# A change to a kernel

A Trainium2 kernel in raw Bass for eight cores. Each change is traced through the code before it is run; then its result is given, and at the end why.

## The inputs

From the reference program:

~~~python
D_MODEL = 1024
BATCH = 16
SEQ = 2048
DEPTH = 1
DEC_BATCH = 8
DEC_SEQ = 2048
PAST_LEN = 128
N_HEADS = 8
HEAD_DIM = 64
V_HEAD_DIM = 2 * HEAD_DIM
QK_WIDTH = 2 * N_HEADS * HEAD_DIM
V_WIDTH = N_HEADS * V_HEAD_DIM
N_FOURIER_GROUPS = 4
FOURIER_GROUP = 128
FOURIER_WIDTH = N_FOURIER_GROUPS * FOURIER_GROUP
IN_WIDTH = 2 * QK_WIDTH + V_WIDTH + FOURIER_WIDTH
N_BRANCHES = 2
D_FF = 4 * D_MODEL
ROPE_THETA = 10000.0
Q_BLOCK = 128
EPS = 1e-6
LAMBDA_STD = 0.1
kernel_name = "gated_diffattn_fnet_encoder"
def setup_inputs(seed: int = 0) -> dict:
    key = jax.random.key(seed)
    ks = jax.random.split(key, 20)
    f32 = jnp.float32
    def nrm(k, shape, scale):
        return jax.random.normal(k, shape, f32) * scale
    def gain(k, shape):
        return 1.0 + 0.02 * jax.random.normal(k, shape, f32)
    L = DEPTH
    return {
        "x_prompt": jax.random.normal(ks[0], (BATCH, SEQ, D_MODEL), f32),
        "x_sample": jax.random.normal(ks[1], (DEC_BATCH, DEC_SEQ, D_MODEL), f32),
        "g_mix": gain(ks[2], (L, D_MODEL)),
        "w_in": nrm(ks[3], (L, D_MODEL, IN_WIDTH), D_MODEL ** -0.5),
        "g_q": gain(ks[4], (L, HEAD_DIM)),
        "g_k": gain(ks[5], (L, HEAD_DIM)),
        "lam_q1": nrm(ks[6], (L, HEAD_DIM), LAMBDA_STD),
        "lam_k1": nrm(ks[7], (L, HEAD_DIM), LAMBDA_STD),
        "lam_q2": nrm(ks[8], (L, HEAD_DIM), LAMBDA_STD),
        "lam_k2": nrm(ks[9], (L, HEAD_DIM), LAMBDA_STD),
        "g_sub": gain(ks[10], (L, V_HEAD_DIM)),
        "w_attn_br": nrm(ks[11], (L, V_WIDTH, D_MODEL), V_WIDTH ** -0.5),
        "w_four_br": nrm(ks[12], (L, FOURIER_WIDTH, D_MODEL), FOURIER_WIDTH ** -0.5),
        "w_gate": nrm(ks[13], (L, D_MODEL, N_BRANCHES * D_MODEL), D_MODEL ** -0.5),
        "b_gate": nrm(ks[14], (L, N_BRANCHES * D_MODEL), 0.02),
        "w_out": nrm(ks[15], (L, D_MODEL, D_MODEL), D_MODEL ** -0.5),
        "g_mlp": gain(ks[16], (L, D_MODEL)),
        "w_up": nrm(ks[17], (L, D_MODEL, D_FF), D_MODEL ** -0.5),
        "w_down": nrm(ks[18], (L, D_FF, D_MODEL), D_FF ** -0.5),
    }
~~~

## The kernel

This version passes the check below. Parts that the changes do not touch are left out, as marked.

~~~python
import math
from contextlib import ExitStack
import numpy as np
import ml_dtypes
import concourse.bass as bass
import concourse.mybir as mybir
from concourse.bass_utils import run_bass_kernel_spmd
F32 = mybir.dt.float32
BF16 = mybir.dt.bfloat16
AF = mybir.ActivationFunctionType
ALU = mybir.AluOpType
AX = mybir.AxisListType
N_CORES = 8
SEQ = 2048
DM = 1024
NSEQ_CORE = 3
NT = SEQ // 128
NTC = SEQ // 512
EPS = 1e-6
LAMBDA_INIT = 0.8 - 0.6 * math.exp(-0.3 * 0)
ENGS = ("pe", "act", "dve", "pool", "sp")
EMBED_WAIT = True
class Instr:
    __slots__ = ("eng", "fn", "deps", "is_dma", "sem", "target", "signal")
    def __init__(self, eng, fn, is_dma=False):
        self.eng = eng
        self.fn = fn
        self.deps = []
        self.is_dma = is_dma
        self.sem = None
        self.target = 0
        self.signal = False
class Prog:
    def __init__(self, nc, stack):
        self.nc = nc
        self.stack = stack
        self.streams = {e: [] for e in ENGS}
        self.writer = {}
        self.readers = {}
        self.eng_sem = {}
        for e in ("pe", "act", "dve", "pool"):
            self.eng_sem[e] = stack.enter_context(nc.semaphore("ms_" + e))
        self.dma_sems = {}
# ... lines 44 to 59 left out
    def op(self, eng, fn, reads=(), writes=()):
        ins = Instr(eng, fn)
        self._track(ins, reads, writes)
        self.streams[eng].append(ins)
        return ins
    def dma(self, eng, fn, slot, reads=(), writes=()):
        ins = Instr(eng, fn, is_dma=True)
        if slot not in self.dma_sems:
            sem = self.stack.enter_context(self.nc.semaphore("dq%d" % len(self.dma_sems)))
            self.dma_sems[slot] = [sem, 0]
        ent = self.dma_sems[slot]
        ent[1] += 16
        ins.sem, ins.target = ent[0], ent[1]
        self._track(ins, reads, writes)
        self.streams[eng].append(ins)
        return ins
    @staticmethod
    def _needed(ins, dep, kind):
        if dep.is_dma:
            return True
        if dep.eng == ins.eng and not ins.is_dma:
            return ins.eng != "pe"
        return True
# ... lines 83 to 128 left out
CELL = 256
NPAIR = 14
O_P = 0
O_OB, O_SQ, O_RS = 28672, 29696, 30208
O_MIX = 31232
O_X1 = 35328
O_HB2 = (43520, 44544)
O_FRC = 43520
O_RL = 43520
O_H2T = 45568
O_QD = (49664, 50176)
O_KD = (50688, 52736)
O_V = (54784, 56832)
O_UT = 58880
O_OT = (75264, 79360)
O_LH, O_L1, O_L2, O_C, O_E = 83456, 84480, 85504, 86528, 87552
NRING = 4
O_RING = 88064
OVN = O_RING + NRING * 4096
P_HT, P_U, P_PREP = 0, 16384, 26624
P_X = (34816, 36864, 38912)
P_HB = (40960, 41984)
P_FR = 34816
P_QK = (43008, 45056)
P_T0, P_T1 = 43008, 50688
P_TB = 83456
P_COS, P_SIN = 54784, 75264
LAG = 2
GATE_AT = 150
NSLOT = 166
def ovc(lo, n):
    return [("ov", c) for c in range(lo // CELL, (lo + n + CELL - 1) // CELL)]
def build_program(nseq, debug=False):
    nc = bass.Bass("TRN2", target_bir_lowering=False)
    def din(name, shape, dt):
        return nc.dram_tensor(name, list(shape), dt, kind="ExternalInput").ap()
    def dscr(name, shape, dt):
        return nc.dram_tensor(name, list(shape), dt, kind="Internal").ap()
    x_d = din("x", [nseq * SEQ, DM], F32)
# ... lines 168 to 180 left out
    y_d = nc.dram_tensor("y", [nseq * SEQ, DM], F32, kind="ExternalOutput").ap()
# ... lines 182 to 185 left out
    wb_fo = dscr("wb_fo", [128, 4096], BF16)
# ... lines 187 to 193 left out
    fr_d = dscr("fr_s", [2, 128, 4, SEQ], BF16)
    with ExitStack() as st:
        P = Prog(nc, st)
        def sb(name, shape, dt):
            return st.enter_context(nc.sbuf_tensor("sb_" + name, list(shape), dt))
        pall = st.enter_context(nc.psum_tensor("pall", [128, 8, 512], F32))
# ... lines 200 to 202 left out
        sm = sb("sm", [128, 32], F32)
# ... lines 204 to 209 left out
        epsc = sm[:, 0:1]
# ... lines 211 to 213 left out
        def ovb(lo, n):
            return ov[:, lo:lo + n]
        def ovf(lo, n):
            return ov[:, lo:lo + n].bitcast(F32)
        def bank(i):
            return pall[:, i, :]
        def bres(i):
            return ("bank", i)
        def MM(out, lhsT, rhs, start, stop, reads, writes, tp=None):
            if tp is None:
                P.op("pe", lambda e: e.matmul(out, lhsT=lhsT, rhs=rhs, start=start, stop=stop), reads, writes)
            else:
                P.op("pe", lambda e: e.matmul(out, lhsT=lhsT, rhs=rhs, start=start, stop=stop, tile_position=tp), reads, writes)
        def TR(out, in_, reads, writes):
            P.op("pe", lambda e: e.transpose(out, in_, ident), reads + ["cmat"], writes)
        def ACT(out, in_, func, reads, writes, bias=None, scale=None, accum_out=None):
            kw = {}
            if bias is not None:
                kw["bias"] = bias
            if scale is not None:
                kw["scale"] = scale
            if accum_out is not None:
                kw["accum_out"] = accum_out
            P.op("act", lambda e: e.activation(out=out, in_=in_, func=func, **kw), reads, writes)
        def TT(out, in0, in1, op, reads, writes, eng="dve"):
            P.op(eng, lambda e: e.tensor_tensor(out=out, in0=in0, in1=in1, op=op), reads, writes)
        def STT(out, in0, scalar, in1, op0, op1, reads, writes, eng="dve"):
            P.op(eng, lambda e: e.scalar_tensor_tensor(out=out, in0=in0, scalar=scalar, in1=in1, op0=op0, op1=op1), reads, writes)
        def TS1(out, in0, scalar1, op0, reads, writes, eng="dve"):
            P.op(eng, lambda e: e.tensor_scalar(out=out, in0=in0, scalar1=scalar1, scalar2=None, op0=op0), reads, writes)
        def TS2(out, in0, scalar1, scalar2, op0, op1, reads, writes, eng="dve"):
            P.op(eng, lambda e: e.tensor_scalar(out=out, in0=in0, scalar1=scalar1, scalar2=scalar2, op0=op0, op1=op1), reads, writes)
        def CP(out, in_, reads, writes, eng="dve"):
            if eng == "act":
                ACT(out, in_, AF.Copy, reads, writes)
            else:
                P.op(eng, lambda e: e.tensor_copy(out=out, in_=in_), reads, writes)
        def RCP(out, in_, reads, writes):
            P.op("dve", lambda e: e.reciprocal(out=out, in_=in_), reads, writes)
        def DMA(q, out, in_, slot, reads, writes):
            P.dma(q, lambda e: e.dma_start(out=out, in_=in_), slot, reads=reads, writes=writes)
        DMA("sp", cmat[:], cmat_d, "c0", [], ["cmat"])
        DMA("sp", vecs[:], vecs_d, "c1", [], ["vecs"])
        DMA("sp", lams[:], lams_d, "c2", [], ["lams"])
        DMA("sp", nyq[:], nyq_d, "c4", [], ["nyq"])
        w_in_r = w_in_d.rearrange("(k p) n -> p k n", p=128)
        w_gate_r = w_gate_d.rearrange("(k p) n -> p k n", p=128)
        w_attn_r = w_attn_d.rearrange("(k p) n -> p k n", p=128)
        w_four_r = w_four_d.rearrange("(k p) n -> p k n", p=128)
        w_out_r = w_out_d.rearrange("(k p) n -> p k n", p=128)
        w_up_r = w_up_d.rearrange("(k p) n -> p k n", p=128)
        w_down_r = w_down_d.rearrange("(f p) n -> p f n", p=128)
        ncv = [0]
        def conv(dst, src, res, late=None):
            sl = ("cv", ncv[0])
            ncv[0] += 1
            fn = lambda: DMA("pool", dst, src, sl, [], [res])
            if late is None:
                fn()
            else:
                late.append(fn)
        late_list = []
        def conv_qk(n, after):
            hp, w = n // 2, n % 2
            d = wb_qk[hp].rearrange("p (w k n) -> p w k n", w=2, k=8)
            DMA("pool", d[:, w], w_in_r[:, :, w * 1024 + hp * 256:w * 1024 + (hp + 1) * 256], ("cvq", n), after, [("wqk", hp, w)])
        for jp in range(4):
            d = wb_g[jp].rearrange("p (w k n) -> p w k n", w=2, k=8)
            for w in range(2):
                conv(d[:, w], w_gate_r[:, :, w * 1024 + jp * 256:w * 1024 + (jp + 1) * 256], ("wg", jp, w), late_list)
        for ch in range(2):
            conv(wb_at[ch].rearrange("p (k n) -> p k n", k=8), w_attn_r[:, :, ch * 512:(ch + 1) * 512], ("wat", ch), late_list)
        conv(wb_fo.rearrange("p (k n) -> p k n", k=4), w_four_r, ("wfo",), late_list)
        for ch in range(2):
            conv(wb_out[ch].rearrange("p (k n) -> p k n", k=8), w_out_r[:, :, ch * 512:(ch + 1) * 512], ("wout", ch), late_list)
        for fg in range(8):
            conv(wb_up[fg].rearrange("p (k n) -> p k n", k=8), w_up_r[:, :, fg * 512:(fg + 1) * 512], ("wup", fg), late_list)
        for ch in range(2):
            for o in range(4):
                conv(wb_down[ch * 4 + o].rearrange("p (f n) -> p f n", f=8), w_down_r[:, o * 8:(o + 1) * 8, ch * 512:(ch + 1) * 512],
                     ("wdown", ch * 4 + o), late_list)
        for c, c0 in ((0, 2048), (2, 3072), (1, 2560)):
            conv(wb_vf[c].rearrange("p (k n) -> p k n", k=8), w_in_r[:, :, c0:c0 + 512], ("wvf", c), late_list)
        P.op("dve", lambda e: e.memset(epsc, EPS), [], ["sm_eps"])
        P.op("dve", lambda e: e.memset(lneps, math.log(EPS)), [], ["sm_lneps"])
        lt = ovf(0, 256)
        TT(lt[:, 0:64], lams[:, 0, :], lams[:, 1, :], ALU.mult, ["lams"], ovc(0, 256))
        TT(lt[:, 64:128], lams[:, 2, :], lams[:, 3, :], ALU.mult, ["lams"], ovc(0, 256))
        P.op("dve", lambda e: e.reduce_sum(out=sm[:, 4:5], in_=lt[:, 0:64], axis=AX.X), ovc(0, 256), ["sm_l0"])
        P.op("dve", lambda e: e.reduce_sum(out=sm[:, 5:6], in_=lt[:, 64:128], axis=AX.X), ovc(0, 256), ["sm_l1"])
        ACT(sm[:, 6:8], sm[:, 4:6], AF.Exp, ["sm_l0", "sm_l1"], ["sm_e"])
        TT(sm[:, 8:9], sm[:, 7:8], sm[:, 6:7], ALU.subtract, ["sm_e"], ["sm_d"])
        P.op("dve", lambda e: e.tensor_scalar_add(out=neglam, in0=sm[:, 8:9], scalar1=-LAMBDA_INIT), ["sm_d"], ["neglam"])
        P.op("dve", lambda e: e.tensor_scalar_mul(out=gsub8, in0=gsub, scalar1=1.0 - LAMBDA_INIT), ["vecs"], ["gsub8"])
        gm_bc = gm.unsqueeze(2).to_broadcast([128, 8, 128])
        gmlp_bc = gmlp.unsqueeze(2).to_broadcast([128, 8, 128])
        def rms_rstd(ss_col, rs_col, reads, tagw):
            ACT(sm[:, rs_col:rs_col + 1], sm[:, ss_col:ss_col + 1], AF.Ln, reads + ["sm_eps"], [tagw + "ln"], bias=epsc, scale=1.0 / DM)
            ACT(sm[:, rs_col:rs_col + 1], sm[:, rs_col:rs_col + 1], AF.Exp, [tagw + "ln"], [tagw], scale=-0.5)
        cur = [0]
        events = {}
        def at(slot, fn):
            assert slot >= cur[0], (slot, cur[0])
            events.setdefault(slot, []).append(fn)
        wlist = []
        windex = {}
        wrel = {}
        wnext = [0]
        def wadd(key, src, ncols, reads, q, view=None):
            windex[key] = len(wlist)
            wlist.append((src, ncols, reads, q, view))
        def wchunk_fill(s, qc):
            for ch in range(2):
                wadd((s, qc, "at", ch), wb_at[ch], 4096, [("wat", ch)], "sp")
            wadd((s, qc, "fo"), wb_fo, 4096, [("wfo",)], "sp")
            for ch in range(2):
                wadd((s, qc, "out", ch), wb_out[ch], 4096, [("wout", ch)], "sp")
            for fg in range(8):
                wadd((s, qc, "up", fg), wb_up[fg], 4096, [("wup", fg)], "sp")
            for i in range(8):
                wadd((s, qc, "down", i), wb_down[i], 4096, [("wdown", i)], "sp")
        for s in range(nseq):
            for c in (0, 2, 1):
                wadd((s, "vf", c), wb_vf[c], 4096, [("wvf", c)], "sp")
            wadd((s, "dft"), dft_d[1], 4096, [], "sp")
            for hp in range(4):
                wadd((s, "qk", hp), wb_qk[hp], 4096, [("wqk", hp, 0), ("wqk", hp, 1)], "sp")
            for qc in range(NTC):
                if qc > 0:
                    wchunk_fill(s, qc - 1)
                elif s > 0:
                    wchunk_fill(s - 1, NTC - 1)
                for jp in range(4):
                    wadd((s, qc, "g", jp), wb_g[jp], 4096, [("wg", jp, 0), ("wg", jp, 1)], "sp")
        wchunk_fill(nseq - 1, NTC - 1)
        def wissue(i):
            src, ncols, reads, q, view = wlist[i]
            if i < 3:
                return
            while any(r not in P.writer for r in reads):
                late_list.pop(0)()
            b = i % NRING
            lo = O_RING + b * 4096
            dst = ovb(lo, ncols)
            if view is not None:
                dst = dst.rearrange(view[0], **view[1])
            DMA(q, dst, src, ("ring", b, q), reads, [("ring", b)])
        def wpump():
            while wnext[0] < len(wlist):
                i = wnext[0]
                if i >= NRING and wrel.get(i - NRING, 1 << 30) > cur[0] - LAG:
                    break
                if i >= 3 and any(r not in P.writer for r in wlist[i][2]):
                    break
                wissue(i)
                wnext[0] += 1
        def wuse(key):
            i = windex[key]
            while wnext[0] <= i:
                j = wnext[0]
                assert j < NRING or (j - NRING) in wrel, (key, j)
                wissue(j)
                wnext[0] += 1
            return O_RING + (i % NRING) * 4096, [("ring", i % NRING)]
        def wdone(key):
            wrel[windex[key]] = cur[0]
        fill = [None, 0.0]
        def run_fill(credit):
            while fill[0] is not None and credit > 0:
                try:
                    c = next(fill[0])
                except StopIteration:
                    fill[0] = None
                    fill[1] = 0.0
                    return 0.0
                credit -= c
                fill[1] -= c
            return credit
        bcnt = [0]
        def nb():
            b = bcnt[0] % 8
            bcnt[0] += 1
            return b
        fcnt = [0]
        def fb():
            b = 6 + fcnt[0] % 2
            fcnt[0] += 1
            return b
        def chunk_fill(s, qc):
            r0 = s * SEQ + qc * 512
            oto = O_OT[qc % 2]
            DMA("sp", ovb(O_FRC, 2048).rearrange("p (g t) -> p g t", g=4), fr_d[s % 2, :, :, qc * 512:(qc + 1) * 512], "frc", [("frd", s % 2)], ovc(O_FRC, 2048))
            for j in range(8):
                if j % 4 == 0:
                    wlo, wr = wuse((s, qc, "at", j // 4))
                bA = fb()
                for hh in range(8):
                    MM(bank(bA), ovb(wlo + hh * 512 + (j % 4) * 128, 128), ovb(oto + hh * 512, 512), hh == 0, hh == 7,
                       ovc(oto + hh * 512, 512) + wr, [bres(bA)])
                    if hh == 3:
                        yield 4
                o_s0 = O_UT + j * 2048
                TT(ovf(o_s0, 1024), bank(bA), ovf(o_s0, 1024), ALU.mult, [bres(bA)] + ovc(o_s0, 1024), ovc(o_s0, 1024))
                if j % 4 == 3:
                    wdone((s, qc, "at", j // 4))
                yield 4
            DMA("pool", ovf(O_X1, 8192).rearrange("p (t d) -> p t d", t=4), x_d[r0:r0 + 512, :].rearrange("(t p) d -> p t d", p=128),
                "x1", [], ovc(O_X1, 8192))
            wlo, wr = wuse((s, qc, "fo"))
            for j in range(8):
                bB = fb()
                for g in range(4):
                    MM(bank(bB), ovb(wlo + g * 1024 + j * 128, 128), ovb(O_FRC + g * 512, 512), g == 0, g == 3,
                       ovc(O_FRC + g * 512, 512) + wr, [bres(bB)])
                o_s0, o_s1 = O_UT + j * 2048, O_UT + j * 2048 + 1024
                TT(ovf(o_s1, 1024), bank(bB), ovf(o_s1, 1024), ALU.mult, [bres(bB)] + ovc(o_s1, 1024), ovc(o_s1, 1024))
                TT(ovb(O_MIX + j * 512, 512), ovf(o_s0, 1024), ovf(o_s1, 1024), ALU.add, ovc(o_s0, 2048), ovc(O_MIX + j * 512, 512))
                yield 4
            wdone((s, qc, "fo"))
            def d_norm(tt):
                i = tt % 2
                xo = O_X1 + tt * 2048
                hb2 = ovb(O_HB2[i], 1024)
                c_hb2 = ovc(O_HB2[i], 1024)
                ACT(hb2, ovf(xo, 2048), AF.Square, ovc(xo, 2048), c_hb2 + [("ssy", i)], accum_out=sm[:, 14 + i:15 + i])
                rms_rstd(14 + i, 16 + i, [("ssy", i)], "rsy%d" % i)
                TS1(hb2, ovf(xo, 2048), sm[:, 16 + i:17 + i], ALU.mult, ovc(xo, 2048) + ["rsy%d" % i], c_hb2)
            def d_tr(tt):
                i = tt % 2
                hb2 = ovb(O_HB2[i], 1024)
                c_hb2 = ovc(O_HB2[i], 1024)
                b = fb()
                pt = bank(b).bitcast(BF16)
                for j in range(8):
                    TR(pt[:, j * 128:(j + 1) * 128], hb2[:, j * 128:(j + 1) * 128], c_hb2, [bres(b)])
                lo = O_H2T + tt * 1024
                TT(ovb(lo, 1024).rearrange("p (j t) -> p j t", j=8), pt.rearrange("p (j t) -> p j t", j=8), gmlp_bc, ALU.mult,
                   [bres(b), "vecs"], ovc(lo, 1024))
            wo = [wuse((s, qc, "out", ch)) for ch in range(2)]
            for tt in range(4):
                for ch in range(2):
                    wlo, wr = wo[ch]
                    b = fb()
                    for k in range(8):
                        MM(bank(b), ovb(O_MIX + k * 512 + tt * 128, 128), ovb(wlo + k * 512, 512), k == 0, k == 7,
                           ovc(O_MIX + k * 512, 512) + wr, [bres(b)])
                        if k == 3:
                            yield 4
                    xo = O_X1 + tt * 2048 + ch * 1024
                    TT(ovf(xo, 1024), bank(b), ovf(xo, 1024), ALU.add, [bres(b)] + ovc(xo, 1024), ovc(xo, 1024))
                    if tt == 3:
                        wdone((s, qc, "out", ch))
                    yield 4
                d_norm(tt)
                if tt >= 1:
                    d_tr(tt - 1)
                    yield 2
            yield 16
            d_tr(3)
            yield 6
            for fg in range(8):
                wlo, wr = wuse((s, qc, "up", fg))
                for f4 in range(4):
                    f = fg * 4 + f4
                    b = fb()
                    for k in range(8):
                        MM(bank(b), ovb(wlo + k * 512 + f4 * 128, 128),
                           ovb(O_H2T, 4096).rearrange("p (t k c) -> p t k c", t=4, k=8)[:, :, k, :], k == 0, k == 7,
                           ovc(O_H2T, 4096) + wr, [bres(b)])
                        if k == 3:
                            yield 4
                    rl = O_RL + (f % 4) * 512
                    if f % 2 == 0:
                        ACT(ovb(rl, 512), bank(b), AF.Relu, [bres(b)], ovc(rl, 512))
                    else:
                        TS1(ovb(rl, 512), bank(b), 0.0, ALU.max, [bres(b)], ovc(rl, 512))
                    TT(ovb(O_UT + f * 512, 512), ovb(rl, 512), ovb(rl, 512), ALU.mult, ovc(rl, 512), ovc(O_UT + f * 512, 512))
                    if f4 == 3:
                        wdone((s, qc, "up", fg))
                    yield 4
            for ch in range(2):
                for tt in range(4):
                    b = fb()
                    for o in range(4):
                        wlo, wr = wuse((s, qc, "down", ch * 4 + o))
                        for f8 in range(8):
                            f = o * 8 + f8
                            MM(bank(b), ovb(O_UT + f * 512 + tt * 128, 128), ovb(wlo + f8 * 512, 512), f == 0, f == 31,
                               ovc(O_UT + f * 512, 512) + wr, [bres(b)])
                            if f8 == 3:
                                yield 4
                        if tt == 3:
                            wdone((s, qc, "down", ch * 4 + o))
                        if o < 3:
                            yield 4
                    xo = O_X1 + tt * 2048 + ch * 1024
                    TT(ovf(xo, 1024), bank(b), ovf(xo, 1024), ALU.add, [bres(b)] + ovc(xo, 1024), ovc(xo, 1024))
                    yield 4
            DMA("pool", y_d[r0:r0 + 512, :].rearrange("(t p) d -> p t d", p=128),
                ovf(O_X1, 8192).rearrange("p (t d) -> p t d", t=4), "yst", ovc(O_X1, 8192), [("y", s, qc)])
        FILL_COST = 8 * 12 + 64 + 6 + 16 + 6 + 256 + 256
        def load_qk(h, qc):
            i = h % 2
            DMA("sp", ovb(O_QD[i], 512), q_d[h][:, qc * 512:(qc + 1) * 512], ("qd", i), [("qs", h)], ovc(O_QD[i], 512))
            DMA("sp", ovb(O_KD[i], 2048), k_d[h], ("kd", i), [("ks", h)], ovc(O_KD[i], 2048))
        def load_v(h):
            i = h % 2
            DMA("sp", ovb(O_V[i], 2048), v_d[h].rearrange("p k d -> p (k d)"), ("v", i), [("vs", h // 4)], ovc(O_V[i], 2048))
        B_S, B_O = 4, 5
        def slot_item(i):
            h, u = i // 18, i % 18
            if u == 4:
                return ("c", h - 1, 0) if 1 <= h <= 8 else None
            if u == 5:
                return ("m", h - 2, 0) if 2 <= h <= 8 else None
            if h >= 8:
                return None
            return ("u", h, u if u < 4 else u - 2)
        def prod(i):
            it = slot_item(i)
            if it is None:
                return
            kind, h, kt = it
            sl, bi = i % 2, h % 2
            if kind == "u":
                for m in range(2):
                    rows = slice(64 * m, 64 * m + 64)
                    MM(bank(2 * sl + m), ov[rows, O_KD[bi] + kt * 128:O_KD[bi] + (kt + 1) * 128], ov[rows, O_QD[bi]:O_QD[bi] + 512], True, True,
                       ovc(O_KD[bi] + kt * 128, 128) + ovc(O_QD[bi], 512), [bres(2 * sl + m)])
            elif kind == "c":
                for part in range(2):
                    for m, sel in ((0, sel1), (1, sel2)):
                        rows = slice(64 * m, 64 * m + 64)
                        MM(bank(2 * sl + m), sel[rows, :], ov[rows, O_LH + part * 512:O_LH + part * 512 + 512], part == 0, part == 1,
                           ovc(O_LH + part * 512, 512) + ["cmat"], [bres(2 * sl + m)])
            else:
                ms_mm(2 * sl)
        def ms_mm(b):
            MM(bank(b), onesm, ovb(O_SQ, 512), True, True, ovc(O_SQ, 512) + ["cmat"], [bres(b)])
        def ms_act(b):
            ACT(ovf(O_RS, 1024), bank(b), AF.Ln, [bres(b)], ovc(O_RS, 1024))
            ACT(ovf(O_RS, 1024), ovf(O_RS, 1024), AF.Exp, ovc(O_RS, 1024), ovc(O_RS, 1024), scale=-0.5)
        def plo(gp):
            return O_P + (gp % NPAIR) * 2048
        def cons(i, gp0):
            it = slot_item(i)
            if it is None:
                return
            kind, h, kt = it
            sl = i % 2
            if kind == "u":
                lo = plo(gp0 + 8 * h + kt // 2)
                u = kt % 2
                ACT(ovb(lo, 2048).rearrange("p (m u c) -> p m u c", m=2, u=2)[:, :, u, :], pall[:, 2 * sl:2 * sl + 2, :], AF.Exp,
                    [bres(2 * sl), bres(2 * sl + 1)], ovc(lo + u * 512, 512) + ovc(lo + 1024 + u * 512, 512), scale=0.125)
            elif kind == "c":
                ACT(ovf(O_L1, 2048).rearrange("p (m c) -> p m c", m=2), pall[:, 2 * sl:2 * sl + 2, :], AF.Ln,
                    [bres(2 * sl), bres(2 * sl + 1)], ovc(O_L1, 2048))
                TT(ovf(O_L2, 1024), ovf(O_L1, 1024), ovf(O_L2, 1024), ALU.subtract, ovc(O_L1, 2048), ovc(O_L2, 1024))
            else:
                ms_act(2 * sl)
        def sums(gp, j):
            lo = plo(gp)
            for g in range(4):
                MM(pall[32 * g:32 * g + 32, B_S, :], ones[:, 0:32], ovb(lo + g * 512, 512), j == 0, j == 7,
                   ovc(lo + g * 512, 512) + ["cmat"], [bres(B_S)], tp=(0, 32 * g))
        def cstep(step):
            if step == 0:
                CP(ovb(O_LH, 512), bank(B_S), [bres(B_S)], ovc(O_LH, 512))
                TT(ovb(O_LH + 512, 512), bank(B_S), ovb(O_LH, 512), ALU.subtract, [bres(B_S)] + ovc(O_LH, 512), ovc(O_LH + 512, 512))
            else:
                ACT(ovf(O_L2, 1024), ovf(O_L2, 1024), AF.Exp, ovc(O_L2, 1024), ovc(O_L2, 1024))
                TS1(ovb(O_C, 1024).rearrange("p (u c) -> p u c", u=2), ovf(O_L2, 1024).unsqueeze(1).to_broadcast([128, 2, 512]), neglam, ALU.mult,
                    ovc(O_L2, 1024) + ["neglam"], ovc(O_C, 1024))
                ACT(ovb(O_E, 512), ovf(O_L1, 1024), AF.Exp, ovc(O_L1, 1024) + ["sm_lneps"], ovc(O_E, 512), bias=lneps, scale=2.0)
        def comb(gp):
            lo = plo(gp)
            TT(ovb(lo + 1024, 1024), ovb(lo + 1024, 1024), ovb(O_C, 1024), ALU.mult, ovc(lo + 1024, 1024) + ovc(O_C, 1024), ovc(lo + 1024, 1024))
            TT(ovb(lo, 1024), ovb(lo, 1024), ovb(lo + 1024, 1024), ALU.add, ovc(lo, 2048), ovc(lo, 1024))
        def pv(h, gp, j):
            lo = plo(gp)
            for u in range(2):
                kt = 2 * j + u
                MM(bank(B_O), ovb(O_V[h % 2] + kt * 128, 128), ovb(lo + u * 512, 512), kt == 0, kt == 15,
                   ovc(O_V[h % 2], 2048) + ovc(lo + u * 512, 512), [bres(B_O)])
        def fin(h, qc, step):
            if step == 0:
                CP(ovf(O_OB, 1024), bank(B_O), [bres(B_O)], ovc(O_OB, 1024))
            elif step == 1:
                TT(ovf(O_RS, 1024), ovf(O_OB, 1024), ovf(O_OB, 1024), ALU.mult, ovc(O_OB, 1024), ovc(O_RS, 1024), eng="pool")
                TT(ovb(O_SQ, 512), ovf(O_RS, 1024), ovb(O_E, 512), ALU.add, ovc(O_RS, 1024) + ovc(O_E, 512), ovc(O_SQ, 512), eng="pool")
            else:
                lo = O_OT[qc % 2] + h * 512
                STT(ovb(lo, 512), ovf(O_OB, 1024), gsub8, ovf(O_RS, 1024), ALU.mult, ALU.mult,
                    ovc(O_OB, 1024) + ovc(O_RS, 1024) + ["gsub8"], ovc(lo, 512))
        gbanks = (6, 7, 0, 1, 2, 3)
        def gate_tile(s, qc, g):
            j, gi = g // 2, g % 2
            wlo, wr = wuse((s, qc, "g", j // 2))
            b = gbanks[g % 6]
            for k in range(8):
                MM(bank(b), ovb(wlo + gi * 2048 + k * 256 + (j % 2) * 128, 128),
                   ovb(O_H2T, 4096).rearrange("p (t k c) -> p t k c", t=4, k=8)[:, :, k, :], k == 0, k == 7,
                   ovc(O_H2T, 4096) + wr, [bres(b)])
            lo = O_UT + g * 1024
            ACT(ovf(lo, 1024), bank(b), AF.Sigmoid, [bres(b), "vecs"], ovc(lo, 1024), bias=bg[:, 8 * gi + j:8 * gi + j + 1], scale=1.0)
            if g % 4 == 3:
                wdone((s, qc, "g", j // 2))
        def run_events():
            for fn in events.pop(cur[0], ()):
                fn()
        pairs = [0]
        def attention(s, qc):
            base = cur[0]
            gp0 = pairs[0]
            pairs[0] += 64
            for h in range(8):
                b = base + 18 * h
                if h >= 1:
                    at(b + 5, lambda h=h: load_v(h))
                if h + 1 < 8 and h >= 1:
                    at(b, lambda h=h: load_qk(h + 1, qc))
                at(b + 20, lambda: cstep(0))
                at(b + 24, lambda: cstep(1))
                for j in range(8):
                    gp = gp0 + 8 * h + j
                    t = b + 25 + ((5 * j) // 4 if h < 7 else j)
                    at(t, lambda gp=gp: comb(gp))
                    at(t + 2, lambda h=h, gp=gp, j=j: pv(h, gp, j))
                if h < 7:
                    steps = ((0, 36), (1, 37), (2, 42))
                else:
                    steps = ((0, 35), (1, 36), (2, 42))
                    at(b + 40, lambda: (ms_mm(B_O), ms_act(B_O)))
                for stp, dt in steps:
                    at(b + dt, lambda h=h, stp=stp: fin(h, qc, stp))
            at(base + 128, lambda: DMA("sp", ovb(O_H2T, 4096), h_d[:, qc * 4096:(qc + 1) * 4096], "hc", [("hd",)], ovc(O_H2T, 4096)))
            if qc + 1 < NTC:
                at(base + 127, lambda: load_qk(0, qc + 1))
                at(base + 146, lambda: load_qk(1, qc + 1))
                at(base + 147, lambda: load_v(0))
            elif s + 1 < nseq:
                at(base + 143, lambda: (x_load(s + 1, 0), x_load(s + 1, 1)))
                at(base + 159, lambda: a0_norm(s + 1, 0))
                at(base + 162, lambda: a0_norm(s + 1, 1))
            prod(0)
            prod(1)
            credit = 0.0
            for i in range(NSLOT):
                cons(i, gp0)
                run_events()
                if i < GATE_AT:
                    if late_list and i % 11 == 0:
                        late_list.pop(0)()
                    if fill[0] is not None and i >= 4:
                        credit = run_fill(credit + fill[1] / max(1, GATE_AT - 1 - i) if i < GATE_AT - 1 else 1e9)
                else:
                    if i == GATE_AT:
                        assert fill[0] is None
                    gate_tile(s, qc, i - GATE_AT)
                if i % 2 == 1:
                    prod(i + 1)
                    prod(i + 2)
                    it = slot_item(i - 3) if i >= 3 else None
                    if it is not None and it[0] == "u" and it[2] == 14:
                        for j in range(8):
                            sums(gp0 + 8 * it[1] + j, j)
                wpump()
                cur[0] += 1
        def x_at(s, t):
            return 49664 + t * 2048 if s > 0 and t < 2 else P_X[t % 3]
        def hb_at(s, t):
            return (53760, 43520)[t] if s > 0 and t < 2 else P_HB[t % 2]
        def x_load(s, t):
            lo = x_at(s, t)
            DMA("sp", ovf(lo, 2048), x_d[s * SEQ + t * 128:s * SEQ + (t + 1) * 128, :], ("xa", lo), [], ovc(lo, 2048))
        def a0_norm(s, t):
            i = t % 2
            lo, hl = x_at(s, t), hb_at(s, t)
            xa, c_xa = ovf(lo, 2048), ovc(lo, 2048)
            hb, c_hb = ovb(hl, 1024), ovc(hl, 1024)
            ACT(hb, xa, AF.Square, c_xa, c_hb + [("ssx", i)], accum_out=sm[:, 10 + i:11 + i])
            rms_rstd(10 + i, 12 + i, [("ssx", i)], "rsx%d" % i)
            TS1(hb, xa, sm[:, 12 + i:13 + i], ALU.mult, c_xa + ["rsx%d" % i], c_hb)
        def prep(s):
            def rope_load():
                DMA("sp", ovf(P_COS, 4096), rope_d[:, 0, :], "cos", [], ovc(P_COS, 4096))
                DMA("sp", ovf(P_SIN, 4096), rope_d[:, 1, :], "sin", [], ovc(P_SIN, 4096))
            def a0_tr(t):
                hl = hb_at(s, t)
                hb, c_hb = ovb(hl, 1024), ovc(hl, 1024)
                b = nb()
                pt = bank(b).bitcast(BF16)
                for j in range(8):
                    TR(pt[:, j * 128:(j + 1) * 128], hb[:, j * 128:(j + 1) * 128], c_hb, [bres(b)])
                lo = P_HT + t * 1024
                TT(ovb(lo, 1024).rearrange("p (j t) -> p j t", j=8), pt.rearrange("p (j t) -> p j t", j=8), gm_bc, ALU.mult,
                   [bres(b), "vecs"], ovc(lo, 1024))
            def u_at(a, tau):
                return P_U + a * 2048 + tau * 512
            def fold(t, b):
# ... lines 715 to 719 left out
                elif seg == 2:
                    lo = u_at(2, tau)
                    TT(ovb(lo, 512), ovf(t0, 1024), bank(b), ALU.subtract, [bres(b)] + ovc(t0, 1024), ovc(lo, 512))
                    TT(ovf(t0, 1024), ovf(t0, 1024), bank(b), ALU.add, [bres(b)] + ovc(t0, 1024), ovc(t0, 1024))
                else:
                    l0, l2, l3, l4 = u_at(0, tau), u_at(1, tau), u_at(3, tau), u_at(4, tau)
                    TT(ovb(l3, 512), ovf(t1, 1024), bank(b), ALU.subtract, [bres(b)] + ovc(t1, 1024), ovc(l3, 512))
                    TT(ovf(t1, 1024), ovf(t1, 1024), bank(b), ALU.add, [bres(b)] + ovc(t1, 1024), ovc(t1, 1024))
                    TS1(ovb(l4, 512), ovb(l3, 512), -1.0, ALU.mult, ovc(l3, 512), ovc(l4, 512))
                    TT(ovb(l0, 512), ovf(t0, 1024), ovf(t1, 1024), ALU.add, ovc(t0, 1024) + ovc(t1, 1024), ovc(l0, 512))
                    TT(ovb(l2, 512), ovf(t0, 1024), ovf(t1, 1024), ALU.subtract, ovc(t0, 1024) + ovc(t1, 1024), ovc(l2, 512), eng="pool")
            def proj(t, c):
                wlo, wr = wuse((s, "vf", c))
                if s == 0:
                    i = windex[(s, "vf", c)]
# ... lines 735 to 745 left out
            def v_store(t, c):
                tg = t // 4
                buf = P_PREP + (2 * c + tg % 2) * 2048
                DMA("sp", v_d[4 * c:4 * c + 4].rearrange("h p k d -> p h k d")[:, :, tg * 4:tg * 4 + 4, :].rearrange("p h k d -> p h (k d)"),
                    ovb(buf, 2048).rearrange("p (h x) -> p h x", h=4), ("vst", c, tg % 2), ovc(buf, 2048), [("vs", c)])
            def w_first(i, c0):
                for hf in range(2):
                    l2 = O_UT + (i % 2) * 8192 + hf * 4096
                    DMA("sp", ovf(l2, 4096).rearrange("p (k n) -> p k n", k=4), w_in_r[:, 4 * hf:4 * hf + 4, c0:c0 + 512], ("wf", i % 2, hf), [], ovc(l2, 4096))
            def w_conv(i):
                for hf in range(2):
                    l2 = O_UT + (i % 2) * 8192 + hf * 4096
                    r2 = O_RING + i * 4096 + hf * 2048
                    CP(ovb(r2, 2048), ovf(l2, 4096), ovc(l2, 4096), [("ringh", i, hf)], eng="act" if hf else "dve")
# ... lines 760 to 776 left out
            def vdone(t):
                if t % 4 == 3:
                    v_store(t, 0)
                    v_store(t, 1)
                    DMA("sp", h_d[:, (t // 4) * 4096:(t // 4 + 1) * 4096], ovb(P_HT + (t // 4) * 4096, 4096), ("hst", t // 4),
                        ovc(P_HT + (t // 4) * 4096, 4096), [("hd",)])
# ... lines 783 to 823 left out
            O_YC, O_YS, O_WS = 47104, 47616, 48128
            frT = ovb(P_FR, 8192).rearrange("p (g t) -> p g t", g=4)
            def frc(g, lo, n):
                return ovc(P_FR + g * 2048 + lo, n)
            def dft_gen():
# ... lines 829 to 888 left out
            PB = P_PREP
# ... lines 890 to 893 left out
            NU = 64
            def cosT(tc):
                return ovf(P_COS + tc * 1024, 1024), ovc(P_COS + tc * 1024, 1024)
            def sinT(tc):
                return ovf(P_SIN + tc * 1024, 1024), ovc(P_SIN + tc * 1024, 1024)
# ... lines 899 to 909 left out
            def stB(n):
                o_sq = o_sq_[n % 2]
                ACT(ovb(o_sq, 512), bank(bz_[n]), AF.Square, [bres(bz_[n])], ovc(o_sq, 512))
            def stC(n):
                o_sq = o_sq_[n % 2]
                bs = 3
                bs_[n] = bs
                MM(bank(bs), blk, ovb(o_sq, 512), True, True, ovc(o_sq, 512) + ["cmat"], [bres(bs)])
            def stD(n):
                o_rs = o_rs_[n % 4]
                ACT(ovf(o_rs, 1024), bank(bs_[n]), AF.Ln, [bres(bs_[n]), "sm_eps"], ovc(o_rs, 1024), bias=epsc, scale=1.0)
                ACT(ovf(o_rs, 1024), ovf(o_rs, 1024), AF.Exp, ovc(o_rs, 1024), ovc(o_rs, 1024), scale=-0.5)
            def stE(n):
                gvec = gq if (n // 4) % 2 == 0 else gk
                o_rs, o_xn = o_rs_[n % 4], o_xn_[n % 2]
                STT(ovb(o_xn, 512), bank(bz_[n]), gvec, ovf(o_rs, 1024), ALU.mult, ALU.mult,
                    [bres(bz_[n]), "vecs"] + ovc(o_rs, 1024), ovc(o_xn, 512))
                o_t1 = o_t1_[n % 2]
                ca, cr = cosT(n % 4)
                TT(ovf(o_t1, 1024), ovb(o_xn, 512), ca, ALU.mult, ovc(o_xn, 512) + cr, ovc(o_t1, 1024), eng="pool")
            def stF(n):
                o_xn = o_xn_[n % 2]
                br = 4 + n % 2
                br_[n] = br
                MM(bank(br), rotm, ovb(o_xn, 512), True, True, ovc(o_xn, 512) + ["cmat"], [bres(br)])
            def stG(n):
                tc = n % 4
                dst = P_QK[(n // 4) % 2] + tc * 512
                o_rs, o_xn, o_t1 = o_rs_[n % 4], o_xn_[n % 2], o_t1_[n % 2]
                sa, sr = sinT(tc)
                TT(ovf(o_rs, 1024), bank(br_[n]), sa, ALU.mult, [bres(br_[n])] + sr, ovc(o_rs, 1024))
                TT(ovb(dst, 256), ovf(o_t1, 512), ovf(o_rs, 512), ALU.add, ovc(o_t1, 1024) + ovc(o_rs, 1024), ovc(dst, 512))
                TT(ovb(dst + 256, 256), ovf(o_t1 + 512, 512), ovf(o_rs + 512, 512), ALU.add,
                   ovc(o_t1, 1024) + ovc(o_rs, 1024), ovc(dst, 512), eng="pool")
            def qk_store(n):
                h, which = n // 8, (n // 4) % 2
                i = (n // 4) % 2
                dd, nm = (q_d, "qs") if which == 0 else (k_d, "ks")
                DMA("sp", dd[h], ovb(P_QK[i], 2048), ("qkst", i), ovc(P_QK[i], 2048), [(nm, h)])
            dft = dft_gen()
            dcr = 0.0
            for tau in range(NU + 3):
                dcr += 2.6
                while dft is not None and dcr > 0:
                    c = next(dft, None)
                    if c is None:
                        dft = None
                    else:
# ... lines 958 to 970 left out
                if 0 <= tau - 1 < NU:
                    stE(tau - 1)
                if tau >= 3 and (tau - 3) % 4 == 3:
                    qk_store(tau - 3)
                if s == 0 and tau % 8 == 0 and tau < 32:
                    conv_qk(4 + tau // 8, ovc(P_PREP, 256))
                elif s == 0 and late_list and tau % 6 == 3:
                    late_list.pop(0)()
                if tau == 28:
                    load_qk(0, 0)
                if tau == 36:
                    load_qk(1, 0)
                wpump()
                cur[0] += 1
            assert dft is None
        for s in range(nseq):
            prep(s)
            for qc in range(NTC):
                if qc == 0:
                    load_v(0)
                attention(s, qc)
                if qc + 1 == NTC:
                    while events:
                        run_events()
                        cur[0] += 1
                fill[0] = chunk_fill(s, qc)
                fill[1] = float(FILL_COST)
        while fill[0] is not None:
            run_events()
            run_fill(8.0)
            wpump()
            cur[0] += 1
        assert not events and wnext[0] == len(wlist)
        yres = [("y", s, tc) for s in range(nseq) for tc in range(NTC)]
        P.op("sp", lambda e: None, yres, [])
        P.op("pool", lambda e: None, yres, [])
        P.emit()
    return nc
# ... lines 1009 to 1038 left out
    tp = np.arange(512, dtype=np.int64)
    def table(ks, fn):
        a2 = 2.0 * np.pi * ((tp[:, None] * ks[None, :]) % SEQ).astype(np.float64) / SEQ
        m = (fn(a2) / np.sqrt(float(SEQ))).astype(bf)
        return m.reshape(4, 128, len(ks)).transpose(1, 0, 2).reshape(128, 4 * len(ks))
# ... lines 1044 to 1052 left out
_CACHE = {}
def _run(xs, weights, nseq, debug=False):
# ... lines 1055 to 1066 left out
    vecs[:, 32] = np.tile(g_q, 2)
    vecs[:, 33] = np.tile(g_k, 2)
# ... lines 1069 to 1096 left out
~~~

## The check

Each version is built for the chip and then run in the instruction-level simulator with its race detector on. The run must end, and the outputs must be finite and agree with the reference within bounds. A version can fail by a data race, a semaphore race, a deadlock, NaN or inf, wrong values, a read of memory that it has not written, or a refusal by the build. The simulator fills memory that was never written with NaN and refuses most reads of bytes that still belong to an earlier tile. The race detector takes semaphore waits and drains, with what follows from them, as order. Queue order serves between TensorE's matmuls and transposes, except in the row-tile case below; on another engine it does not order a compute instruction's write after an earlier compute instruction's read, whatever the distance. It also counts as data races, when nothing orders them, two engines on one PSUM bank and 32-partition quadrant, reads included; two matmuls from different row tiles of one tiling mode into one bank and quadrant; and two Pool instructions in which different Q7 cores both read or both write the same 16 partitions, the cores being counted from each operand's start partition. A wait on an engine's compute instruction covers its earlier compute instructions. Most reads of SBUF or PSUM bytes last written under another tensor's name are refused, padding included.

## Change 1, to the kernel above

~~~diff
--- before.py
+++ after.py
@@ -281,9 +281,9 @@
             d = wb_g[jp].rearrange("p (w k n) -> p w k n", w=2, k=8)
             for w in range(2):
                 conv(d[:, w], w_gate_r[:, :, w * 1024 + jp * 256:w * 1024 + (jp + 1) * 256], ("wg", jp, w), late_list)
+        conv(wb_fo.rearrange("p (k n) -> p k n", k=4), w_four_r, ("wfo",), late_list)
         for ch in range(2):
             conv(wb_at[ch].rearrange("p (k n) -> p k n", k=8), w_attn_r[:, :, ch * 512:(ch + 1) * 512], ("wat", ch), late_list)
-        conv(wb_fo.rearrange("p (k n) -> p k n", k=4), w_four_r, ("wfo",), late_list)
         for ch in range(2):
             conv(wb_out[ch].rearrange("p (k n) -> p k n", k=8), w_out_r[:, :, ch * 512:(ch + 1) * 512], ("wout", ch), late_list)
         for fg in range(8):
@@ -323,9 +323,9 @@
             windex[key] = len(wlist)
             wlist.append((src, ncols, reads, q, view))
         def wchunk_fill(s, qc):
+            wadd((s, qc, "fo"), wb_fo, 4096, [("wfo",)], "sp")
             for ch in range(2):
                 wadd((s, qc, "at", ch), wb_at[ch], 4096, [("wat", ch)], "sp")
-            wadd((s, qc, "fo"), wb_fo, 4096, [("wfo",)], "sp")
             for ch in range(2):
                 wadd((s, qc, "out", ch), wb_out[ch], 4096, [("wout", ch)], "sp")
             for fg in range(8):
@@ -399,10 +399,25 @@
             b = 6 + fcnt[0] % 2
             fcnt[0] += 1
             return b
+        def frc_at(qc):
+            return O_FRC if qc < NTC - 1 else 47104
+        def frc_load(s, qc):
+            lo = frc_at(qc)
+            DMA("sp", ovb(lo, 2048).rearrange("p (g t) -> p g t", g=4), fr_d[s % 2, :, :, qc * 512:(qc + 1) * 512], "frc", [("frd", s % 2)], ovc(lo, 2048))
         def chunk_fill(s, qc):
             r0 = s * SEQ + qc * 512
             oto = O_OT[qc % 2]
-            DMA("sp", ovb(O_FRC, 2048).rearrange("p (g t) -> p g t", g=4), fr_d[s % 2, :, :, qc * 512:(qc + 1) * 512], "frc", [("frd", s % 2)], ovc(O_FRC, 2048))
+            fo_in = frc_at(qc)
+            wlo, wr = wuse((s, qc, "fo"))
+            for j in range(8):
+                bB = fb()
+                for g in range(4):
+                    MM(bank(bB), ovb(wlo + g * 1024 + j * 128, 128), ovb(fo_in + g * 512, 512), g == 0, g == 3,
+                       ovc(fo_in + g * 512, 512) + wr, [bres(bB)])
+                o_s1 = O_UT + j * 2048 + 1024
+                TT(ovf(o_s1, 1024), bank(bB), ovf(o_s1, 1024), ALU.mult, [bres(bB)] + ovc(o_s1, 1024), ovc(o_s1, 1024))
+                yield 4
+            wdone((s, qc, "fo"))
             for j in range(8):
                 if j % 4 == 0:
                     wlo, wr = wuse((s, qc, "at", j // 4))
@@ -412,24 +427,15 @@
                        ovc(oto + hh * 512, 512) + wr, [bres(bA)])
                     if hh == 3:
                         yield 4
-                o_s0 = O_UT + j * 2048
+                o_s0, o_s1 = O_UT + j * 2048, O_UT + j * 2048 + 1024
                 TT(ovf(o_s0, 1024), bank(bA), ovf(o_s0, 1024), ALU.mult, [bres(bA)] + ovc(o_s0, 1024), ovc(o_s0, 1024))
+                TT(ovb(O_MIX + j * 512, 512), ovf(o_s0, 1024), ovf(o_s1, 1024), ALU.add, ovc(o_s0, 2048), ovc(O_MIX + j * 512, 512))
                 if j % 4 == 3:
                     wdone((s, qc, "at", j // 4))
                 yield 4
-            DMA("pool", ovf(O_X1, 8192).rearrange("p (t d) -> p t d", t=4), x_d[r0:r0 + 512, :].rearrange("(t p) d -> p t d", p=128),
-                "x1", [], ovc(O_X1, 8192))
-            wlo, wr = wuse((s, qc, "fo"))
-            for j in range(8):
-                bB = fb()
-                for g in range(4):
-                    MM(bank(bB), ovb(wlo + g * 1024 + j * 128, 128), ovb(O_FRC + g * 512, 512), g == 0, g == 3,
-                       ovc(O_FRC + g * 512, 512) + wr, [bres(bB)])
-                o_s0, o_s1 = O_UT + j * 2048, O_UT + j * 2048 + 1024
-                TT(ovf(o_s1, 1024), bank(bB), ovf(o_s1, 1024), ALU.mult, [bres(bB)] + ovc(o_s1, 1024), ovc(o_s1, 1024))
-                TT(ovb(O_MIX + j * 512, 512), ovf(o_s0, 1024), ovf(o_s1, 1024), ALU.add, ovc(o_s0, 2048), ovc(O_MIX + j * 512, 512))
-                yield 4
-            wdone((s, qc, "fo"))
+                if j == 0:
+                    DMA("pool", ovf(O_X1, 8192).rearrange("p (t d) -> p t d", t=4), x_d[r0:r0 + 512, :].rearrange("(t p) d -> p t d", p=128),
+                        "x1", [], ovc(O_X1, 8192))
             def d_norm(tt):
                 i = tt % 2
                 xo = O_X1 + tt * 2048
@@ -492,23 +498,24 @@
                         wdone((s, qc, "up", fg))
                     yield 4
             for ch in range(2):
-                for tt in range(4):
-                    b = fb()
+                for tp in range(2):
+                    bs = (fb(), fb())
                     for o in range(4):
                         wlo, wr = wuse((s, qc, "down", ch * 4 + o))
-                        for f8 in range(8):
-                            f = o * 8 + f8
-                            MM(bank(b), ovb(O_UT + f * 512 + tt * 128, 128), ovb(wlo + f8 * 512, 512), f == 0, f == 31,
-                               ovc(O_UT + f * 512, 512) + wr, [bres(b)])
-                            if f8 == 3:
-                                yield 4
-                        if tt == 3:
-                            wdone((s, qc, "down", ch * 4 + o))
-                        if o < 3:
+                        for t2 in range(2):
+                            tt = 2 * tp + t2
+                            for f8 in range(8):
+                                f = o * 8 + f8
+                                MM(bank(bs[t2]), ovb(O_UT + f * 512 + tt * 128, 128), ovb(wlo + f8 * 512, 512), f == 0, f == 31,
+                                   ovc(O_UT + f * 512, 512) + wr, [bres(bs[t2])])
+                                if f8 == 3:
+                                    yield 4
+                            if o == 3:
+                                xo = O_X1 + tt * 2048 + ch * 1024
+                                TT(ovf(xo, 1024), bank(bs[t2]), ovf(xo, 1024), ALU.add, [bres(bs[t2])] + ovc(xo, 1024), ovc(xo, 1024))
+                            if t2 == 1 and tp == 1:
+                                wdone((s, qc, "down", ch * 4 + o))
                             yield 4
-                    xo = O_X1 + tt * 2048 + ch * 1024
-                    TT(ovf(xo, 1024), bank(b), ovf(xo, 1024), ALU.add, [bres(b)] + ovc(xo, 1024), ovc(xo, 1024))
-                    yield 4
             DMA("pool", y_d[r0:r0 + 512, :].rearrange("(t p) d -> p t d", p=128),
                 ovf(O_X1, 8192).rearrange("p (t d) -> p t d", t=4), "yst", ovc(O_X1, 8192), [("y", s, qc)])
         FILL_COST = 8 * 12 + 64 + 6 + 16 + 6 + 256 + 256
@@ -606,11 +613,11 @@
                 lo = O_OT[qc % 2] + h * 512
                 STT(ovb(lo, 512), ovf(O_OB, 1024), gsub8, ovf(O_RS, 1024), ALU.mult, ALU.mult,
                     ovc(O_OB, 1024) + ovc(O_RS, 1024) + ["gsub8"], ovc(lo, 512))
-        gbanks = (6, 7, 0, 1, 2, 3)
+        gbanks = (6, 7, 4)
         def gate_tile(s, qc, g):
             j, gi = g // 2, g % 2
             wlo, wr = wuse((s, qc, "g", j // 2))
-            b = gbanks[g % 6]
+            b = gbanks[g % 3]
             for k in range(8):
                 MM(bank(b), ovb(wlo + gi * 2048 + k * 256 + (j % 2) * 128, 128),
                    ovb(O_H2T, 4096).rearrange("p (t k c) -> p t k c", t=4, k=8)[:, :, k, :], k == 0, k == 7,
@@ -654,10 +661,15 @@
                 at(base + 147, lambda: load_v(0))
             elif s + 1 < nseq:
                 at(base + 143, lambda: (x_load(s + 1, 0), x_load(s + 1, 1)))
-                at(base + 159, lambda: a0_norm(s + 1, 0))
-                at(base + 162, lambda: a0_norm(s + 1, 1))
-            prod(0)
-            prod(1)
+                at(base + 158, lambda: (a0_sq(s + 1, 0), a0_sq(s + 1, 1)))
+                at(base + 162, lambda: (a0_rs(s + 1, 0), a0_rs(s + 1, 1)))
+            if qc == 0:
+                prod(0)
+                prod(1)
+            if qc + 1 < NTC:
+                at(base + 152, lambda: frc_load(s, qc))
+                at(base + 160, lambda: (prod(0), prod(1)))
+            at(base + GATE_AT, lambda: ACT(sm[:, 18:19], epsc, AF.Sigmoid, ["sm_eps"], ["sm_t"]))
             credit = 0.0
             for i in range(NSLOT):
                 cons(i, gp0)
@@ -665,12 +677,14 @@
                 if i < GATE_AT:
                     if late_list and i % 11 == 0:
                         late_list.pop(0)()
-                    if fill[0] is not None and i >= 4:
+                    if fill[0] is not None:
                         credit = run_fill(credit + fill[1] / max(1, GATE_AT - 1 - i) if i < GATE_AT - 1 else 1e9)
                 else:
                     if i == GATE_AT:
                         assert fill[0] is None
                     gate_tile(s, qc, i - GATE_AT)
+                    if i == NSLOT - 1:
+                        ACT(sm[:, 18:19], epsc, AF.Exp, ["sm_eps"], ["sm_t"])
                 if i % 2 == 1:
                     prod(i + 1)
                     prod(i + 2)
@@ -687,12 +701,18 @@
         def x_load(s, t):
             lo = x_at(s, t)
             DMA("sp", ovf(lo, 2048), x_d[s * SEQ + t * 128:s * SEQ + (t + 1) * 128, :], ("xa", lo), [], ovc(lo, 2048))
+        def a0_sq(s, t):
+            i = t % 2
+            lo, hl = x_at(s, t), hb_at(s, t)
+            ACT(ovb(hl, 1024), ovf(lo, 2048), AF.Square, ovc(lo, 2048), ovc(hl, 1024) + [("ssx", i)], accum_out=sm[:, 10 + i:11 + i])
         def a0_norm(s, t):
+            a0_sq(s, t)
+            a0_rs(s, t)
+        def a0_rs(s, t):
             i = t % 2
             lo, hl = x_at(s, t), hb_at(s, t)
             xa, c_xa = ovf(lo, 2048), ovc(lo, 2048)
             hb, c_hb = ovb(hl, 1024), ovc(hl, 1024)
-            ACT(hb, xa, AF.Square, c_xa, c_hb + [("ssx", i)], accum_out=sm[:, 10 + i:11 + i])
             rms_rstd(10 + i, 12 + i, [("ssx", i)], "rsx%d" % i)
             TS1(hb, xa, sm[:, 12 + i:13 + i], ALU.mult, c_xa + ["rsx%d" % i], c_hb)
         def prep(s):
@@ -983,6 +1003,8 @@
                 wpump()
                 cur[0] += 1
             assert dft is None
+            if s > 0:
+                frc_load(s - 1, NTC - 1)
         for s in range(nseq):
             prep(s)
             for qc in range(NTC):
@@ -993,6 +1015,8 @@
                     while events:
                         run_events()
                         cur[0] += 1
+                    if s + 1 == nseq:
+                        frc_load(s, qc)
                 fill[0] = chunk_fill(s, qc)
                 fill[1] = float(FILL_COST)
         while fill[0] is not None:
~~~

### Trace

1. The hunks in order, without judgement:
   - The `wfo` conversion moves ahead of `wat` in `late_list`.
   - `wchunk_fill` lists `fo` before `at`, which shifts ring indices.
   - `frc_at` and `frc_load` are new. The tile sits at 43520 for qc 0..2 and at 47104 for qc 3.
   - `chunk_fill` runs `fo` first and then `at`. O_MIX is written in the `at` loop, and the `x1` load comes after `at` j=0.
   - The down loop holds two banks per pair of row tiles.
   - `gbanks` becomes (6, 7, 4).
   - In `attention`, a0 is split over slots 158 and 162, prod(0)/prod(1) move to base+160, and `frc_load` sits at base+152. Dummy ACTs write `sm[:, 18:19]`, and the fill starts at i=0.
   - `a0_sq` and `a0_rs` are split out.
   - `frc_load` calls are added after prep and after the last attention.

2. Ring order. The list now reads g0..g3, fo, at0, at1, out0, out1, up0.., and use follows the same order. fo replaces g0's slot, at0 g1's, at1 g2's and out0 g3's. All g keys are released during slots 150..165. out1 replaces fo, which `wdone((s, qc, "fo"))` releases before `at` begins. up0 replaces at0, also released. For (s,3) with a following sequence, the four entries before fo are qk0..qk3 of s+1, the same kind of predecessors that at0 had. The assertion `(j - NRING) in wrel` holds for the printed keys. A missing conversion is popped by `while any(r not in P.writer ...)`, so its new place in `late_list` only changes when it is issued.

3. Down loop. For ch=0, tp=0, `bs` is 6 and 7 in some order. o=0..3 each run t2=0 and t2=1, so the groups interleave but in different banks. `start` is f==0 and `stop` is f==31 for each tt. The Trainium skill's PSUM page says a start flag clears bits only in its own bank and quadrants, so neither group clears the other's. At tp=1 the banks return, and the first matmul follows the add that reads them through `bres(bs[t2])`. All four weight buffers are needed twice; `wdone` comes only at t2==1 and tp==1, after the f8 loop. down4 is asked for at ch=1, tp=0, and down0 is released by then. The last trip, ch=1, tp=1, o=3, adds tt=2 and tt=3, then `y` is stored with `ovc(O_X1, 8192)` as a read. Yields: 2·2·4·2·8 = 256, agreeing with FILL_COST.

4. Does `at` read head 7 of O_OT before it is emitted? `fin(7, step 2)` is at 126+42=168, slot 2 of the next attention, and the old guard `i >= 4` is gone. FILL_COST is 96+64+6+16+6+256+256 = 700, so the credit is about 4.7 per slot. The eight fo yields go: slot 0 j=0,1; slots 1..4 j=2..5; slot 5 j=6,7. The first `at` matmuls come at slot 6, and events of slot 2 precede them. In the qc=3 case `while events` drains all of them before the fill is created. The fo part reads no O_OT, so the question closes.

5. The frc tile at 43520..45568. O_RL and O_HB2 share it, but only inside the fill, which must be finished at slot 150 (`assert fill[0] is None`). The load at 152 takes dependencies through `ovc(lo, 2048)`. After it, fo reads from slot 0; `d_norm` and O_RL write only later. `a0_sq(s + 1, 1)` writes 43520, yet only at qc=3, when no frc tile is there.

6. The frc tile at 47104..49152, inside O_H2T (45568..49664). For a sequence with a successor, the load follows the whole of prep(s+1), including the O_YC, O_YS and O_WS users of the same cells. Attention(s+1,0) runs fo in slots 0..5; `d_tr` and the `hc` load at slot 128 write H2T afterwards. For the last sequence the load follows all gate matmuls, which are recorded readers. `fr_d[s % 2]` still holds s, because prep(s+1) uses the other half. `dft_gen` is left out; the index rests on the printed `s % 2`.

7. One semaphore, "frc", now serves two addresses. Could two loads be in flight? Load (s,2) is waited for by the fo matmuls of attention(s,3). Load (s,3) has dependencies on later PE gate matmuls, or on prep work after them. Load (s+1,0) waits for O_RL users, whose matmuls follow fo(s,3) on PE. Each increment therefore follows the earlier wait.

8. Gate bank 4. Head 7's `sums` are emitted at i=145, since slot_item(142) is kt 14. `cstep(0)` reads bank 4 at slot 146. Gate g=2 first writes it at slot 152, with `bres(4)` tracked against the DVE reads. The last use is g=14 at slot 164, read by Sigmoid; the next `sums` come at i=19 and take that reader as a dependency. `sums` uses (0, 32g), column tiles starting at row 0, so no second row tile appears. Bank 5 stays with pv until slot 160, the copy at 161 and `ms_mm` at 166; no gate uses it.

9. Early prod(0), prod(1) at slot 160, banks 0..3. The last users are item 148 ("c", banks 0 and 1) and item 149 ("m", bank 2), consumed by cons at 148 and 149. Gates no longer touch these banks. prod from i=149 on meets only None, including items 166 and 167, where h=9. KD[0] and QD[0] for qc+1 are loaded at 127, and head 6's last prods are emitted by slot 125. qc==0 still issues both at its own start, and qc=3 schedules none, so each attention has exactly one pair before cons(0).

10. O_X1 is loaded after `at` j=0. Cells 35328..43520 touch neither O_MIX (ends 35328) nor the frc tile (starts 43520). The earlier `yst` read and prep's P_FR use are tracked. O_MIX j now needs s1 already multiplied by fo; all eight were emitted first, and `ovc(o_s0, 2048)` covers both halves.

11. a0 split. x loads at 143 precede Square at 158. `hb_at` gives 53760 and 43520, disjoint from both x tiles (49664..53760). ssx0 and ssx1 sit in separate columns. `a0_rs` at 162 precedes its reader in prep. The order Square, then TS1 on the same cells, is tracked.

12. The dummy ACTs read `epsc`, written under "sm_eps", and write column 18. Columns 0, 4..8 and 10..17 are visibly used; those of neglam, lneps and gsub8 are in lines left out, so this is not fully closed. Nothing reads "sm_t". Sigmoid and Exp of 1e-6 are finite, and ScalarE may write SBUF.

13. Deadlock: every dependency points to an instruction emitted earlier, and the streams keep emission order, so the added SP loads close no cycle by the printed lines.

14. Weighing: no fault was reached. The riskiest new access is the frc tile at 47104 inside O_H2T, closed by `frc_load(s - 1, NTC - 1)` after `assert dft is None` and by fo running before `d_tr`. The remaining doubt is column 18 and the unseen tracker. The forecast is a pass.

Verdict before the run: it passes the check (chance of passing: 89 in 100).

### Result

The version failed with a data race.

~~~text
RaceCondition: Single-core race (core 0)
WRITE(sb_sm) without proper synchronization with prior op READ(sb_sm) which is DVE instruction #1293, but this WRITE is only synchronized with DVE instructions through #1292.
Prior Instruction I-28911 : DVE TensorScalarPtr wait:S[ms_act]>=1121 out=[dt.bfloat16@sb_ov_set+53760:[[104448, 128], [1, 1024]]] in=[dt.float32@sb_ov_set+24832:[[52224, 128], [1, 1024]], dt.float32@sb_sm_set+12:[[32, 128], [1, 1]]] op0=AluOpType.mult reverse0=False op1=AluOpType.bypass reverse1=False apply_transpose=False is_tensor_scalar_addr=False is_scalar_tensor_tensor=False is_tensor_tensor_scan=False negate_second_output=False  update:S[ms_dve]++1
Current Instruction I-24307 : ACT Activation wait:S[ms_act]>=1131 out=[dt.float32@sb_sm_set+12:[[32, 128], [1, 1]]] in=[dt.float32@sb_sm_set+10:[[32, 128], [1, 1]], dt.float32@sb_sm_set:[[32, 128], [1, 1]], 0.0009765625, 0] func=ActivationFunctionType.Ln  update:S[ms_act]++1
~~~

## Trying a fix

The Ln (Activation) overwrites column 12 of `sm` while the DVE scale, #1293, may still read it. Output 53760 marks that scale as `TS1` in `a0_rs(s + 1, 0)`; the Ln is likely tile 2's in the next prep. `rms_rstd` tags its Ln write only `tagw + "ln"`, whereas `TS1` reads under "rsx0", so no dependency joins them. Formerly `TS1` came at slot 159, before head 7's bank copy at 126+35=161. `ms_mm(B_O)` at 166 waits for that copy and `ms_act` for the matmul, covering it by accident. The line `at(base + 162, ...)` puts `TS1` behind the copy, which is #1292. A repair must order every Ln after the old scale's read: tagging the Ln with `tagw` does this for all four columns, "rsy" included, whereas moving the slot would leave the slip.

~~~diff
--- before.py
+++ after.py
@@ -309,5 +309,5 @@
         gmlp_bc = gmlp.unsqueeze(2).to_broadcast([128, 8, 128])
         def rms_rstd(ss_col, rs_col, reads, tagw):
-            ACT(sm[:, rs_col:rs_col + 1], sm[:, ss_col:ss_col + 1], AF.Ln, reads + ["sm_eps"], [tagw + "ln"], bias=epsc, scale=1.0 / DM)
+            ACT(sm[:, rs_col:rs_col + 1], sm[:, ss_col:ss_col + 1], AF.Ln, reads + ["sm_eps"], [tagw + "ln", tagw], bias=epsc, scale=1.0 / DM)
             ACT(sm[:, rs_col:rs_col + 1], sm[:, rs_col:rs_col + 1], AF.Exp, [tagw + "ln"], [tagw], scale=-0.5)
         cur = [0]
~~~

The Ln now counts as a writer of "rsx0", so it takes the earlier `TS1` as a dependency and waits for DVE; columns 13, 16 and 17 gain the same order. The dependency points only to earlier emitted instructions, so no cycle arises, and no memory or semaphore is added. The first sequence's attentions evidently ran, which speaks for column 18 and the early `prod` pair. A later fault around the frc tile at 47104 could still be hidden; it looks tracked. Chance of passing: 88 in 100.

The patched version passed the check.

The run confirms that the Ln's missing tag was the fault and that no other fault stopped the check; the patched version was not run on a chip. The patch cures it: each Ln waits for the last multiply that reads its column, and the change stays whole. Columns 13, 16 and 17 gain the same record, though no run tested them alone. That the Ln is tile 2's is a guess at left-out calls in `prep`.

## Why change 1 failed

In a tracker that goes by hand-written names, two accesses to one column on different engines get an edge of their own only if they share a name; otherwise only a chain of other waits can order them. The tracker itself is in lines left out, so this rule comes from the code's tags and the message. Before the change only a chain through head 7's bank copy protected the column. The overview page of the Trainium skill calls unsynchronised access a real hazard, but ACT runs ten instructions between, so whether a chip's value would be overwritten in time is unclear (not run).

The trace in hindsight. Step 11 went wrong. It said "`ssx0` and `ssx1` sit in separate columns" and "The order Square, then TS1 on the same cells, is tracked", which covers the hb cells and the sum columns but not the rstd columns 12 and 13. The tags in `rms_rstd` were never compared with the bytes written. The move from slot 159 to 162 was noted without asking which later DVE instruction ACT had been covered by; `steps = ((0, 35), (1, 36), (2, 42))` gives it. `hb_at` also shows that tile 2 does not reuse tile 0's buffer, so Square gives no cover. Step 14 confined the doubt to column 18 and the tracker, whereas the missing tag is printed; the patched version passed with column 18 as it was. The slots in steps 4 and 8 and the yields' total credit of 256 in step 3 hold.

To carry over. When an operation moves to a later slot in a kernel that tracks dependencies by hand-written tags, compare each tag with the bytes written, and check whether an untagged write-after-read had relied on a wait reached through a neighbouring instruction that the move now passes.
